# A change to a kernel

A Trainium2 kernel in raw Bass. Each change is traced through the code before it is run; then its result is given, and at the end why.

## The inputs

From the reference program:

~~~python
D_MODEL = 1024
BATCH = 1
SEQ = 512
DEPTH = 2
MEM_LEN = 256
N_EVEN = (DEPTH + 1) // 2
N_ODD = DEPTH // 2
MIX_WIDTH = D_MODEL
EPS = 1e-6
Q_BLOCK = 128
HGRN_DIM = 128
HGRN_WIDTH = MIX_WIDTH // 2
HGRN_HEADS = HGRN_WIDTH // HGRN_DIM
HGRN_CHUNK = 64
DIFF_WIDTH = MIX_WIDTH - HGRN_WIDTH
DIFF_HEADS = 4
DIFF_V_DIM = DIFF_WIDTH // DIFF_HEADS
DIFF_QK_DIM = DIFF_V_DIM // 2
FOX_WIDTH = MIX_WIDTH // 2
FOX_HEADS = 8
FOX_DIM = FOX_WIDTH // FOX_HEADS
CONV_CH = MIX_WIDTH - FOX_WIDTH
CONV_WIDTH = 31
XATTN_HEADS = 4
XATTN_DIM = D_MODEL // XATTN_HEADS
D_FF = 2816
EVEN_IN = 4 * HGRN_WIDTH + 3 * DIFF_WIDTH
EVEN_SPLITS = [HGRN_WIDTH, 2 * HGRN_WIDTH, 3 * HGRN_WIDTH, 4 * HGRN_WIDTH,
               4 * HGRN_WIDTH + DIFF_WIDTH, 4 * HGRN_WIDTH + 2 * DIFF_WIDTH]
ODD_IN = 3 * FOX_WIDTH + FOX_HEADS + 2 * CONV_CH
ODD_SPLITS = [FOX_WIDTH, 2 * FOX_WIDTH, 3 * FOX_WIDTH, 3 * FOX_WIDTH + FOX_HEADS,
              3 * FOX_WIDTH + FOX_HEADS + CONV_CH]
~~~

The reference program's inputs, by name, type and shape:

~~~text
x: float32 [1, 512, 1024]
mem: float32 [1, 256, 1024]
ffn_norm_pre: float32 [2, 2, 1024]
ffn_norm_post: float32 [2, 2, 1024]
ffn_w_gate: float32 [2, 2, 1024, 2816]
ffn_w_up: float32 [2, 2, 1024, 2816]
ffn_w_down: float32 [2, 2, 2816, 1024]
mix_norm_pre: float32 [2, 1024]
mix_norm_post: float32 [2, 1024]
even_w_in: float32 [1, 1024, 3584]
even_w_out: float32 [1, 1024, 1024]
hgrn_lb_logits: float32 [1, 512]
hgrn_norm_g: float32 [1, 512]
diff_lambda: float32 [1, 4, 64]
diff_norm_g: float32 [1, 512]
odd_w_in: float32 [1, 1024, 2568]
odd_w_out: float32 [1, 1024, 1024]
fox_f_bias: float32 [1, 8]
conv_w: float32 [1, 31, 512]
conv_b: float32 [1, 512]
conv_ln_g: float32 [1, 512]
conv_ln_b: float32 [1, 512]
xattn_norm_pre: float32 [2, 1024]
xattn_norm_post: float32 [2, 1024]
mem_norm_g: float32 [2, 1024]
xattn_w_q: float32 [2, 1024, 1024]
xattn_w_kv: float32 [2, 1024, 2048]
xattn_w_o: float32 [2, 1024, 1024]
~~~

## The kernel

This version passes the check below. Parts that the changes do not touch are left out, as marked.

~~~python
import math
from collections import Counter
import numpy as np
import concourse.bass as bass
from concourse import mybir
D = 1024
SEQ = 512
MEM = 256
FF = 2816
DEPTH = 2
assert (DEPTH + 1) // 2 == 1
P = 128
KT = D // P
TT = SEQ // P
MT = MEM // P
# ... lines 16 to 23 left out
HALF = SEQ // 2
# ... lines 25 to 30 left out
MEM_G, HGRN_G, DIFF_G, CONV_B, LN_G, LN_B, CONV_TAPS = 64, 80, 84, 88, 92, 96, 100
# ... lines 32 to 49 left out
ODD_COLS = [("d_g", 2056), ("c_f", 1536), ("d_a", 1544), ("c_q", 0), ("c_k", 512), ("c_v", 1024)]
# ... lines 51 to 55 left out
def build(nc, A, out):
    f32, f32r, bf16, i8 = mybir.dt.float32, mybir.dt.float32r, mybir.dt.bfloat16, mybir.dt.int8
    ALU, ACT, AX = mybir.AluOpType, mybir.ActivationFunctionType, mybir.AxisListType
    MUL, ADD, SUB = ALU.mult, ALU.add, ALU.subtract
# ... lines 60 to 69 left out
    NB = 4 * SEQ
# ... lines 71 to 87 left out
    ident = place("ident", [P, P])
# ... lines 89 to 112 left out
    mem_in = place("mem_in", [P, MT, D], f32, ring_at)
# ... lines 114 to 143 left out
    UN = CONV_T * (U0 + SEQ)
# ... lines 145 to 155 left out
    m_hi = [place(f"m_hi{n}", [P, KT, MEM], f32r, c) for n, c in enumerate((x_at + NB * FLOAT, y_at + NB * FLOAT))]
    m_lo = [place("m_lo0", [P, KT, MEM], f32r, x_at + 3 * NB * FLOAT), place("m_lo1", [P, KT, MEM], f32r, memT_at)]
    x_k = [place(f"x_k{n}", [P, KT, MEM], f32, at(c)) for n, c in enumerate((2 * NB, UN + 5 * NB + 3072))]
    x_v = [place(f"x_v{n}", [P, MT, D], f32, at(c)) for n, c in enumerate((4 * NB, UN))]
    x_q = [place(f"x_q{n}", [P, KT, SEQ], f32, at(c)) for n, c in enumerate((5 * NB, UN + NB))]
    x_probs = [even_probs, (place("x_probs1", [P, 2, 2, SEQ], f32, at(9216)),
                            place("x_probsT1", [P, 2 * TT, P], f32, at(11264)))]
    PS = nc.alloc_psum_tensor("ps", [P, 8, 512], f32)
    flat = lambda t: t.rearrange("p a b -> p (a b)")
    blocks_of = lambda b0, b1: PS[:, b0:b1, :].rearrange("p a (b j) -> p (a b) j", j=P)
    def sem(name):
        return nc.alloc_semaphore(name)
    x_loaded = [sem("first_half_loaded"), sem("second_half_loaded")]
    mem_loaded, rows_loaded, rest_loaded, small_loaded, stored = map(sem, (
        "mem_loaded", "rows_loaded", "rest_loaded", "small_loaded", "stored"))
    raw_full = [sem(f"raw_full{i}") for i in range(RAW_SLOTS)]
    hi_made, lo_made, pieces_used = map(sem, ("hi_made", "lo_made", "pieces_used"))
    bank_free = [sem("even_banks_free"), sem("odd_banks_free")]
    vector_step, scalar_step, pool_step = map(sem, ("vector_step", "scalar_step", "pool_step"))
    consts_ready, tables_ready, vec_ready, rest_ready, mem_squared, mem_scaled, memT_ready, lam_exp = map(sem, (
        "consts_ready", "tables_ready", "vec_ready", "rest_ready", "mem_squared", "mem_scaled", "memT_ready", "lam_exp"))
    transposed, x_transposed, post_gain_loaded, post_gain_used = map(sem, (
        "transposed", "x_transposed", "post_gain_loaded", "post_gain_used"))
    h_ready, xhi_ready, xlo_ready, m_hi_ready, m_lo_ready = map(sem, (
        "h_ready", "xhi_ready", "xlo_ready", "m_hi_ready", "m_lo_ready"))
    h_squared, ring_squared, ring_summed = map(sem, ("h_squared", "ring_squared", "ring_summed"))
    var_ready, rstd_ready, rstd_in_split, mean_ready, spread_ready, spread_used = map(sem, (
        "var_ready", "rstd_ready", "rstd_in_split", "mean_ready", "spread_ready", "spread_used"))
    gate_scaled, up_scaled, gate_silu, product_ready, mid_hi_ready, mid_lo_ready = map(sem, (
        "gate_scaled", "up_scaled", "gate_silu", "product_ready", "mid_hi_ready", "mid_lo_ready"))
    tile_done, y_ready, y_squared, proj_ready, v_ready, y_mixed = map(sem, (
        "tile_done", "y_ready", "y_squared", "proj_ready", "v_ready", "y_mixed"))
    scores_ready, negmax_ready, exp_done, probs_ready = map(sem, (
        "scores_ready", "negmax_ready", "exp_done", "probs_ready"))
# ... lines 190 to 195 stand in the diff
        "decay_ready", "cross_ready", "cross_scores", "cross_copied", "cum_ready", "cum_hi_ready", "cum_lo_ready"))
    sigmoid_ready, conv_ready, conv_added, conv_summed, conv_centred, conv_scaled = map(sem, (
        "sigmoid_ready", "conv_ready", "conv_added", "conv_summed", "conv_centred", "conv_scaled"))
    y_silu, cv_scaled = sem("y_silu"), sem("cv_scaled")
    STAGES = stages()
    SQUARES_AT = [5, 9, 13]
    SPREAD_AT = [1, 2, 3, 4, 6, 10, 14]
    SCALED_AT = [n + 2 for n in SPREAD_AT]
    HI_AT = [n + 1 for n in SCALED_AT[:4]]
    ADDED = 4
    TOKENS = [slice(0, HALF), slice(HALF, SEQ)]
# ... lines 207 to 213 left out
    def group_pieces(kind, g, n, arg=None):
# ... lines 215 to 221 left out
    def from_h(kind, arg):
        return kind in ("even_in", "odd_in", "xq") or (kind == "gate_up" and arg[1] == 0)
    def gain_of(kind, l, arg):
        return {"even_in": MIX_PRE, "odd_in": MIX_PRE, "xq": X_PRE}[kind] + l * KT if kind != "gate_up" else \
            FFN_PRE + (2 * l + arg[0]) * KT
    def ends_sublayer(kind, arg):
        return kind in ("mix_out", "xo") or (kind == "down" and arg[1] == 1)
# ... lines 229 to 236 left out
    def tile(t):
        return slice(t * P, (t + 1) * P)
    def columns(g):
        return slice(g * GC, (g + 1) * GC)
    piece_gain = []
    for kind, l, arg, ng, n in STAGES:
        for g in range(ng):
            for i in range(group_pieces(kind, g, n, arg)):
# ... lines 245 to 247 left out
                piece_gain.append(None if not gated else [first + k for k in range(KT)] if wide else
# ... lines 249 to 252 left out
    class Engine:
        def __init__(self, eng, chain):
            self.eng, self.chain = eng, chain
            self.made, self.seen, self.last = Counter(), Counter(), None
            self.piece = self.group = 0
        def run(self, ins, s=None, n=1):
            s = self.chain if s is None else s
            self.made[s.name] += n
            ins.then_inc(s, n)
            self.last = (s, self.made[s.name])
        def own(self):
            self.eng.wait_ge(*self.last)
        def await_(self, s, n=1):
            self.seen[s.name] += n
            self.eng.wait_ge(s, self.seen[s.name])
# ... lines 268 to 278 left out
    def _(sp):
        def load_x(half):
            sp.dma_start(h[:, 2 * half:2 * half + 2, :],
                         A["x"][0][half * HALF:(half + 1) * HALF].rearrange("(t p) d -> p t d", p=P)).then_inc(x_loaded[half], 16)
# ... lines 283 to 294 left out
        def load(base, g, halves):
# ... lines 296 to 298 left out
            for dst, src in halves(slot):
                sp.dma_start(dst, src).then_inc(raw_full[slot], 16)
        def two_rows(w, k0, c0):
# ... lines 302 to 311 left out
        def four_rows(w, k0, c0):
            def halves(slot):
                dst = raw[:, slot].rearrange("p a (b n) -> p (a b) n", n=256)
# ... lines 315 to 318 left out
        def forget_rows(w, c0):
            def halves(slot):
                dst = raw[:, slot].rearrange("p a (b n) -> p (a b) n", n=P)
# ... lines 322 to 326 left out
        for kind, l, arg, ng, np_ in STAGES:
# ... lines 328 to 348 left out
            for g in range(ng):
                for n_piece in range(group_pieces(kind, g, np_, arg)):
# ... lines 351 to 361 left out
                    elif kind == "odd_in":
                        name, c0 = ODD_COLS[g]
# ... lines 364 to 379 left out
        for n, (t, c0, c1) in enumerate(parts):
            sp.wait_ge(h_ready, TT * (ended - 1) + n + 1)
            sp.dma_start(out[0, t * P:(t + 1) * P, c0:c1], h[:, t, c0:c1]).then_inc(stored, 16)
        sp.wait_ge(stored, 16 * len(parts))
    @block.gpsimd
    def _(pool):
        E = Engine(pool, pool_step)
# ... lines 387 to 397 left out
        def power(n, c0=0, to=rstd, of=var):
# ... lines 399 to 429 left out
        for kind, l, arg, ng, np_ in STAGES:
# ... lines 431 to 436 left out
            if kind == "gate_up":
                def multiply(n):
                    pool.wait_ge(gate_silu, n)
                    pool.wait_ge(up_scaled, n)
                    g.tensor_tensor(up[:], gate[:], up[:], MUL).then_inc(product_ready, 1)
# ... lines 442 to 471 left out
    def _(act):
        E = Engine(act, scalar_step)
        a = nc.scalar.activation
        def split(n):
# ... lines 476 to 479 left out
            if gains is None:
                a(flat(whi[:, slot]), flat(raw[:, slot]), ACT.Copy).then_inc(hi_made, 1)
# ... lines 482 to 490 left out
        def open_hi(t, bank, bs=(0, 1)):
# ... lines 492 to 549 left out
        def square_into_ring(src):
# ... lines 551 to 553 left out
            dst = ring[:, n % 4, :]
            if len(src.shape) == 3:
                dst = dst.rearrange("p (a n) -> p a n", n=HALF)
            E.run(a(dst, src, ACT.Square), ring_squared)
        def input_hi(k, ready=None):
            if ready is not None:
                E.await_(ready)
            E.run(a(xhi[:, k, :], y[:, k, :], ACT.Copy), xhi_ready)
# ... lines 562 to 573 left out
        def memory_input(l, ks=range(KT)):
            for k in ks:
                E.run(a(m_hi[l % 2][:, k, :], memT[:, k, :], ACT.Copy,
                        scale=vec[:, MEM_G + l * KT + k:MEM_G + l * KT + k + 1]), m_hi_ready)
        def exponents_of(nk_of, probs):
            t0 = E.seen[probsT_ready.name]
            def exponents(i):
                E.await_(negmax_ready)
                if i >= 2:
                    act.wait_ge(probsT_ready, t0 + i - 1)
                nk = nk_of(i)
                for m in range(2):
                    E.run(a(probs[:, i % 2, m, 0:nk], PS[:, 2 * (i % 2) + m, 0:nk], ACT.Exp,
                            bias=negmax[:, i % 2, m:m + 1],
                            accum_out=rowsum[:, i % 2, m:m + 1]), exp_done)
# ... lines 589 to 598 left out
        def attention(n_steps, n_blocks, o_copy, exponents, probsT, meanwhile=None, kv_layer=None, started=False,
                      kv_at=range(KV_PIECES), normalize=None, y_parts=0):
            base = E.piece
            o0 = E.seen[o_ready.name]
            for i in range(n_steps + 2):
                if i < n_steps and (i >= 2 or not started):
                    exponents(i)
                if kv_layer is not None and i - 1 in kv_at:
                    split(base + kv_at.index(i - 1) + LOOKAHEAD)
                if i >= 2:
                    E.await_(o_ready)
                    dst, src = o_copy(i - 2)
                    E.run(a(dst, src, ACT.Copy), o_copied)
                if 1 <= i <= n_steps:
                    E.await_(probsT_ready)
                    if i >= 2:
                        act.wait_ge(o_ready, o0 + i - 1)
                    n = n_blocks(i - 1)
                    E.run(a(probsT[:, 0:n, :], blocks_of(4, 6)[:, 0:n, :], ACT.Copy), probsT_copied)
                if normalize is not None and 2 <= i < n_steps:
                    normalize(i)
                if kv_layer is not None and i - 1 in kv_at and kv_at.index(i - 1) % 2 == 1:
                    n = kv_at.index(i - 1)
                    act.wait_ge(pieces_used, base + n + 1 + SPLIT_SLOTS)
                    copy_kv(kv_layer, n // 2)
                if i >= TT + 2 and (i - TT - 2) % TT == 0 and (i - TT - 2) // TT < y_parts:
                    E.own()
                    input_hi((i - TT - 2) // TT)
                if meanwhile is not None:
                    meanwhile(i)
            if kv_layer is not None:
                E.piece += len(kv_at)
# ... lines 631 to 663 left out
        for n_stage, (kind, l, arg, ng, np_) in enumerate(STAGES):
# ... lines 665 to 668 left out
            if kind == "gate_up":
                for g in range(ng):
# ... lines 671 to 679 left out
                    a(mid_hi[:, 2 * g:2 * g + 2, :], up[:], ACT.Copy).then_inc(mid_hi_ready, 1)
# ... lines 681 to 684 left out
            for g in range(straight(kind, ng)):
# ... lines 686 to 689 left out
                for kp in range(3 if arg == "late_kv" else 0, group_pieces(kind, g, np_, arg)):
# ... lines 691 to 696 left out
                    if kind == "xq" and g == 1 and kp >= 2:
                        if kp == 2:
                            exponents = exponents_of(lambda i: MEM, x_probs[l % 2][0])
# ... lines 700 to 702 left out
                    if column_name(kind, g) == "c_v":
                        if kp == 2:
                            exponents = exponents_of(lambda i: (i % TT + 1) * P, fox_probs[0])
# ... lines 706 to 715 left out
                elif name in TOKEN_MAJOR:
                    dst = {"a_i": a_v, "b_v": b_v, "c_v": c_v}[name]
                    E.group_done()
                    for t in range(TT):
                        if name == "c_v" and t % 2:
                            continue
                        E.run(a(dst[:, t, :], PS[:, bank + t, :], ACT.Copy, scale=rstd_in[:, t:t + 1]), v_ready)
# ... lines 723 to 725 left out
                else:
                    E.await_(proj_ready)
                    if name == "a_f":
                        E.run(a(a_k[:], a_b[:], ACT.Sigmoid, scale=-1.0))
                    elif name == "a_g":
                        E.run(a(a_g[:], a_g[:], ACT.Silu))
                    elif name == "d_g":
                        E.run(a(sg[:], sg[:], ACT.Sigmoid), sigmoid_ready)
                    elif name == "c_f":
                        E.run(a(c_z[:, 1, :], c_z[:, 0, :], ACT.Abs))
                        E.own()
                        E.run(a(c_z[:, 1, :], c_z[:, 1, :], ACT.Exp, scale=-1.0))
# ... lines 738 to 740 left out
                        E.run(a(cum_hi[:], c_z[:, 0, :], ACT.Copy), cum_hi_ready)
                E.group += 1
            if kind == "even_in":
# ... lines 744 to 764 left out
                E.await_(proj_ready, 2)
                for t in range(TT):
                    E.run(a(b_v[:, t, :], PS[:, b_bank + t, :], ACT.Copy, scale=rstd_in[:, t:t + 1]), v_ready)
                E.release_banks()
                E.group += 1
                def copy_cross(pair):
                    E.await_(cross_scores)
                    for n in range(2):
                        E.run(a(cross[:, CROSS_SLOT[2 * pair + n], 0:6, :],
                                blocks_of(3 * pair, 3 * pair + 3)[:, 6 * n:6 * n + 6, :], ACT.Copy), cross_copied)
                def copy_o(hd):
                    E.await_(o_ready)
                    E.run(a(y[:, hd, :], PS[:, O_BANK[hd], :], ACT.Copy), o_copied)
                    E.own()
                    square_into_ring(y[:, hd, :])
                exponents = exponents_of(lambda i: (i % TT + 1) * P, even_probs[0])
# ... lines 781 to 783 left out
                memory_input(l, range(4, KT))
                exponents(0)
                copy_o(0)
                copy_o(1)
                exponents(1)
                copy_o(2)
                copy_o(3)
                def meanwhile(i):
# ... lines 792 to 794 left out
                    if i in HI_AT:
                        input_hi(HI_AT.index(i), y_mixed)
                attention(16, lambda i: i % TT + 1,
                          lambda i: (y[:, 4 + i // TT, i % TT * P:(i % TT + 1) * P], PS[:, 6, 0:P]),
                          exponents, even_probs[1], meanwhile, l, True)
                E.group_done()
                for k in range(len(HI_AT), KT):
                    input_hi(k, y_mixed)
            if kind == "odd_in":
                E.group_done()
                attention(16, lambda i: 2 * (i % TT + 1),
                          lambda i: (y[:, i // TT, i % TT * P:(i % TT + 1) * P], PS[:, 6, 0:P]),
                          exponents, fox_probs[1], None, l, True, FOX_KV_AT, normalize_fox, 3)
                E.group_done()
                E.own()
                input_hi(3)
                split_next()
                for c in range(CONV_T):
                    E.await_(conv_centred)
                    square_into_ring(conv[:, c, :])
                split_next()
                split_next()
                for c in range(CONV_T):
                    E.await_(conv_scaled)
                    E.run(a(conv[:, c, :], conv[:, c, :], ACT.Silu, scale=vec[:, LN_G + c:LN_G + c + 1],
                            bias=vec[:, LN_B + c:LN_B + c + 1]), y_silu)
                    E.own()
                    E.run(a(xhi[:, 4 + c, :], conv[:, c, :], ACT.Copy), xhi_ready)
# ... lines 823 to 832 stand in the diff
    @block.vector
    def _(dve):
        E = Engine(dve, vector_step)
        v = nc.vector
        def split(n):
            slot = n % RAW_SLOTS
            dve.wait_ge(hi_made, n + 1)
            gains = piece_gain[n]
            if gains is None:
                v.tensor_tensor(flat(wlo[:, slot]), flat(raw[:, slot]), flat(whi[:, slot]).bitcast(f32),
# ... lines 843 to 845 left out
            for k, c in enumerate(gains):
                last = v.scalar_tensor_tensor(out=lo[:, k, :], in0=full[:, k, :], scalar=vec[:, c:c + 1],
                                              in1=hi[:, k, :].bitcast(f32), op0=MUL, op1=SUB)
# ... lines 849 to 853 left out
        def variance(src, n, cols):
            E.run(v.tensor_scalar(var[:, 0:cols], src, 1.0 / n, EPS, MUL, ADD), var_ready)
# ... lines 856 to 859 left out
        def input_lo(k, src=None):
            E.await_(xhi_ready)
            E.run(v.tensor_tensor(xlo[:, k, :], y[:, k, :] if src is None else src, xhi[:, k, :].bitcast(f32), SUB),
                  xlo_ready)
        def open_lo(t, bank, bs=(0, 1)):
# ... lines 865 to 876 left out
        def memory_lo(l, ks=range(KT)):
            for k in ks:
                E.await_(m_hi_ready)
                c = MEM_G + l * KT + k
                E.run(v.scalar_tensor_tensor(out=m_lo[l % 2][:, k, :], in0=memT[:, k, :], scalar=vec[:, c:c + 1],
                                             in1=m_hi[l % 2][:, k, :].bitcast(f32), op0=MUL, op1=SUB), m_lo_ready)
        ended = [0]
        def close_sublayer(kind, n, n_stage):
# ... lines 885 to 894 left out
            def gained(t, g, bank):
                y_tile = y_rows[:, t, columns(g)]
                src = y_tile if kind == "down" else PS[:, bank + t, :]
                E.run(v.tensor_tensor(y_tile, src, post_gain[:, columns(g)], MUL),
# ... lines 899 to 922 left out
            def update(t, made, parts=1):
                dve.wait_ge(*made)
                E.await_(rstd_ready)
                for n_part in range(parts):
                    part = h[:, t, n_part * D // parts:(n_part + 1) * D // parts]
                    E.run(v.scalar_tensor_tensor(out=part, in0=y_rows[:, t, n_part * D // parts:(n_part + 1) * D // parts],
                                                 scalar=rstd[:, t:t + 1], in1=part, op0=MUL, op1=ADD), h_ready)
# ... lines 930 to 975 left out
        def softmax_of(nk_of, differential, probs, reciprocal_only=False):
            def maximum(i):
# ... lines 978 to 980 left out
            def normalize(i):
                j, nk = i % 2, nk_of(i)
                E.await_(exp_done, 2)
                E.run(v.reciprocal(recip[:, j, :], rowsum[:, j, :]), recip_ready if reciprocal_only else None)
                if reciprocal_only:
                    return
                E.own()
                p0, p1 = probs[:, j, 0, 0:nk], probs[:, j, 1, 0:nk]
                if differential:
                    E.run(v.tensor_scalar(p1, p1, recip[:, j, 1:2], lam[:, 6:7], MUL, MUL))
                    E.own()
                    E.run(v.scalar_tensor_tensor(out=p0, in0=p0, scalar=recip[:, j, 0:1], in1=p1,
                                                 op0=MUL, op1=ADD), probs_ready)
                else:
                    E.run(v.tensor_scalar(p0, p0, recip[:, j, 0:1], None, MUL), probs_ready)
                    E.run(v.tensor_scalar(p1, p1, recip[:, j, 1:2], None, MUL), probs_ready)
            return maximum, normalize
        def attention(n_steps, maximum, normalize, differential, meanwhile=None, with_kv=False, started=False,
                      kv_at=range(KV_PIECES), y_parts=0, recip_first=False):
            for i in range(2 if started else 0, n_steps + 1):
                if recip_first and i >= 3:
                    normalize(i - 1)
                if i < n_steps:
                    maximum(i)
                if i >= 1 and not recip_first:
                    normalize(i - 1)
                if meanwhile is not None:
                    meanwhile(i)
                for done in (0, 1) if started and i == 2 else (i - 1,):
                    if with_kv and done in kv_at:
                        split(E.piece + LOOKAHEAD + kv_at.index(done))
                if i >= TT + 3 and (i - TT - 3) % TT == 0 and (i - TT - 3) // TT < y_parts:
                    input_lo((i - TT - 3) // TT)
            if with_kv:
                E.piece += len(kv_at)
# ... lines 1016 to 1037 left out
        def memory_scale():
            E.seen[rstd_ready.name] += 1
            dve.wait_ge(rstd_ready, E.seen[rstd_ready.name])
            for t in range(MT):
                E.run(v.tensor_scalar(mem_in[:, t, :], mem_in[:, t, :], rstd[:, 8 + t:9 + t], None, MUL), mem_scaled)
# ... lines 1043 to 1045 left out
        def conv_steps():
            last = [None] * CONV_T
            for pair in range(0, CONV_T, 2):
                for w, c in ((w, pair + n) for w in range(CONV_W) for n in range(2)):
                    tap = vec[:, CONV_TAPS + CONV_T * w + c:CONV_TAPS + CONV_T * w + c + 1]
                    if w == 0:
                        E.run(v.tensor_scalar(conv[:, c, :], u[:, c, 0:SEQ], tap,
                                              vec[:, CONV_B + c:CONV_B + c + 1], MUL, ADD))
                    else:
                        dve.wait_ge(*last[c])
                        E.run(v.scalar_tensor_tensor(out=conv[:, c, :], in0=u[:, c, w:w + SEQ], scalar=tap,
                                                     in1=conv[:, c, :], op0=MUL, op1=ADD),
# ... lines 1058 to 1064 left out
        E.run(v.tensor_copy(ident_r[:], ident[:]))
# ... lines 1066 to 1078 left out
        for n_stage, (kind, l, arg, ng, np_) in enumerate(STAGES):
# ... lines 1080 to 1082 left out
            if kind == "gate_up":
                for g in range(ng):
# ... lines 1085 to 1105 left out
                    rows_scale = rsb[:].unsqueeze(1).broadcast_to([P, 2, SEQ])
                    v.tensor_tensor(gate[:], PS[:, bank:bank + 2, :], rows_scale, MUL).then_inc(gate_scaled, 1)
                    if mids > 1:
                        dve.wait_ge(mid_lo_ready, mids - 1)
                    v.tensor_tensor(up[:], PS[:, bank + 2:bank + 4, :], rows_scale, MUL).then_inc(up_scaled, 1)
# ... lines 1111 to 1121 left out
            if kind == "even_in":
                E.await_(tables_ready)
                E.run(v.tensor_copy(head_sel[:], head_sel_f[:]))
                E.run(v.tensor_scalar(alibi[:], position[:], slope[:, 0:1], None, MUL))
                E.own()
            for g in range(straight(kind, ng)):
# ... lines 1128 to 1132 left out
                for kp in range(3 if arg == "late_kv" else 0, group_pieces(kind, g, np_, arg)):
# ... lines 1134 to 1136 left out
                        split_next()
                    if stats and (g, kp) == (0, 1):
                        input_spread(other)
                    if kind == "xq" and g == 1 and kp == 2:
                        maximum, normalize = softmax_of(lambda i: MEM, False, x_probs[l % 2][0])
                        maximum(0)
                    if name == "c_v" and kp == 2:
                        maximum, normalize = softmax_of(lambda i: (i % TT + 1) * P, False, fox_probs[0], True)
                        maximum(0)
# ... lines 1146 to 1151 stand in the diff
                        E.await_(sigmoid_ready)
                        E.run(v.tensor_tensor(sg[:], sg[:], rsb[:].unsqueeze(1).broadcast_to([P, 4, SEQ]), MUL))
                        E.own()
                    if kind == "odd_in" and g >= 3:
                        convolve(5 if g < 4 else 4)
                    if name == "c_v" and kp == 3:
                        normalize(1)
                    if name == "a_g":
                        if kp == 0:
# ... lines 1161 to 1165 left out
                        for t in range(TT):
                            tok = slice(t * P, (t + 1) * P)
                            E.run(v.tensor_tensor_scan(a_b[:, kp, tok], ones[:], logf[:, kp, tok], 0.0, MUL, ADD))
# ... lines 1169 to 1175 left out
                elif name == "c_v":
                    E.group_done()
                    for t in range(1, TT, 2):
                        E.run(v.tensor_scalar(c_v[:, t, :], PS[:, bank + t, :], rstd_in[:, t:t + 1], None, MUL),
                              cv_scaled)
                elif name in TOKEN_MAJOR:
                    pass
                elif name == "c_f":
                    E.group_done()
                    E.run(v.tensor_tensor(c_z[:, 0, :], PS[0:FOX_HEADS, bank, :], rsb[0:FOX_HEADS, :], MUL))
                    E.release_banks()
                    E.run(v.tensor_scalar(c_z[:, 0, :], c_z[:, 0, :], fbias[:, 0:1], None, ADD), proj_ready)
# ... lines 1188 to 1191 left out
                    E.run(v.tensor_tensor_scan(c_z[:, 2, :], ones[0:FOX_HEADS, 0:1].broadcast_to([FOX_HEADS, SEQ]),
                                               c_z[:, 0, :], 0.0, MUL, ADD))
                    E.own()
                    E.run(v.tensor_scalar(c_z[:, 0, :], c_z[:, 2, :], -1.0, None, MUL), cum_ready)
                    E.await_(cum_hi_ready)
                    E.run(v.tensor_tensor(cum_lo[:], c_z[:, 0, :], cum_hi[:].bitcast(f32), SUB), cum_lo_ready)
                else:
                    E.group_done()
                    dst = {"a_f": a_b, "a_q": a_q, "a_g": a_g, "d_g": sg, "c_q": c_q, "c_k": c_k}.get(name)
                    dst = dst[:] if dst is not None else u[:, :, U0:] if name == "d_a" else \
                        x_q[l % 2][:, 4 * g:4 * g + 4, :]
                    scale = {"c_q": 0.125}.get(name, 0.0625 if kind == "xq" else None)
# ... lines 1204 to 1209 stand in the diff
                    E.release_banks()
                    if name == "d_a":
                        E.own()
                E.group += 1
            if kind == "even_in":
                E.run(v.memset(scoresT[:], 0.0))
                base, done = E.piece, LOOKAHEAD
                b_bank = 4 * (E.group % 2)
                level_bank = 4 - b_bank
                def split_to(done, n):
# ... lines 1220 to 1222 left out
                def b_group(dst, bank, scale):
                    E.piece += 4
                    E.group_done()
                    E.run(v.scalar_tensor_tensor(out=dst[:], in0=PS[:, bank:bank + 4, :], scalar=scale,
                                                 in1=rsb[:].unsqueeze(1).broadcast_to([P, 4, SEQ]), op0=MUL, op1=MUL),
                          proj_ready)
# ... lines 1229 to 1244 left out
                def level_mul(n):
# ... lines 1246 to 1250 left out
                    E.run(v.tensor_tensor(dl, dl, kl, MUL))
                    E.run(v.tensor_tensor(dr, dr, qr, MUL), level_ready)
                def level_merge(n):
                    for half in range(2):
                        E.await_(level_scores)
                        if n:
                            dve.wait_ge(level_merged, 2 * n - 1 + half)
                        bank = level_bank + 2 * half
                        E.run(v.copy_predicated(scoresT[:, 8 * half:8 * half + 8, :],
                                                level_mask[:, n, :].unsqueeze(1).broadcast_to([P, 8, P]),
                                                blocks_of(bank, bank + 2)), level_merged)
                n_levels = len(LEVELS)
                level_sub(0)
                for n in range(n_levels + 1):
# ... lines 1265 to 1271 left out
                    for m, dst, scale in ((4, b_q, 0.125), (8, b_k, 1.0)):
                        if b_pieces(n) >= m > b_pieces(n - 1):
                            b_group(dst, b_bank, scale)
# ... lines 1275 to 1279 left out
                E.run(v.tensor_tensor(lv[:, 0, :], lv[:, 0, :], flat(a_q[:]), MUL))
                E.run(v.tensor_tensor(lv[:, 1, :], lv[:, 1, :], flat(a_k[:]), MUL))
                E.own()
                kd = lv[:, 1, :].rearrange("p (h t j) -> p h t j", t=TT, j=P)
                for J in range(2):
                    E.run(v.tensor_tensor(kd2[:, :, J, :], kd[:, :, J, :],
                                          tile_decay[:, :, J + 1:J + 2].broadcast_to([P, 4, P]), MUL))
                E.own()
                E.run(v.tensor_tensor(kd3[:], kd2[:, :, 0, :], tile_decay[:, :, 2:3].broadcast_to([P, 4, P]), MUL),
# ... lines 1289 to 1293 left out
                def scale_head(k, bank):
                    E.await_(spread_ready)
                    E.run(v.tensor_tensor(y[:, k, :], y[:, k, :], PS[:, bank, :], MUL), head_scaled)
                    E.own()
                    if k < 4:
                        E.run(v.scalar_tensor_tensor(out=y[:, k, :], in0=y[:, k, :],
                                                     scalar=vec[:, HGRN_G + k:HGRN_G + k + 1],
                                                     in1=a_g[:, k, :], op0=MUL, op1=MUL), y_mixed)
                    else:
                        E.run(v.tensor_scalar(y[:, k, :], y[:, k, :], vec[:, DIFF_G + k - 4:DIFF_G + k - 3],
                                              None, MUL), y_mixed)
                def meanwhile(i):
                    if i == 0:
                        memory_lo(l, range(4, KT))
# ... lines 1308 to 1315 left out
                    if i - 1 in HI_AT:
                        input_lo(HI_AT.index(i - 1))
                memory_lo(l, range(0, 4))
                attention(16, *softmax_of(lambda i: (i % TT + 1) * P, True, even_probs[0]), True, meanwhile, True)
                E.group_done()
                for k in range(len(HI_AT), 7):
                    input_lo(k)
# ... lines 1323 to 1325 left out
                E.seen[rstd_ready.name] += 5
                scale_head(7, other + 1)
                input_lo(7)
            if kind == "odd_in":
                E.group_done()
                attention(16, maximum, normalize, False, lambda i: convolve(3 if i < 3 else 5), True, True, FOX_KV_AT, 3,
                          True)
                E.group_done()
                input_lo(3)
# ... lines 1335 to 1338 left out
                E.run(v.tensor_scalar(var[:, 0:TT], PS[:, other, 0:TT], 1.0 / (CONV_T * P), None, MUL), mean_ready)
# ... lines 1340 to 1342 left out
                split_next()
                E.await_(ring_summed, 4)
                variance(PS[:, other, TT:2 * TT], CONV_T * P, TT)
                E.seen[rstd_ready.name] += 1
                split_next()
                E.await_(spread_ready)
                for c in range(CONV_T):
                    E.run(v.tensor_tensor(conv[:, c, :], conv[:, c, :], PS[:, other + 2, :], MUL), conv_scaled)
                dve.wait_ge(pieces_used, E.piece + 1 + SPLIT_SLOTS)
# ... lines 1352 to 1360 stand in the diff
        E = Engine(pe, None)
        mm = nc.tensor.matmul
        def three(out_ap, lh, ll, rh, rl, start, stop, skip_group_check=False):
            mm(out_ap, lh, rl, start=start, stop=False, skip_group_check=skip_group_check)
            mm(out_ap, ll, rh, start=False, stop=False, skip_group_check=skip_group_check)
            return mm(out_ap, lh, rh, start=False, stop=stop, skip_group_check=skip_group_check)
        def kv_piece(l, base, i):
            g, kp = divmod(i, 2)
            weights(base + i)
            if kp == 0:
                if g == KV_GROUPS - 1 and l % 2:
                    pass
                elif g:
                    E.await_(kv_copied)
                else:
                    E.seen[m_lo_ready.name] += KT
                    pe.wait_ge(m_lo_ready, E.seen[m_lo_ready.name])
            slot = (base + i) % SPLIT_SLOTS
            wh, wl = [t[:, slot].rearrange("p a (b n) -> p (a b) n", n=256) for t in (whi, wlo)]
            for j in range(4):
                k = 4 * kp + j
                for c in range(2):
                    cols = slice(c * P, (c + 1) * P)
# ... lines 1384 to 1387 left out
                    last = three(PS[:, 7, c * 256:(c + 1) * 256], *parts, k == 0 and c == 0, k == KT - 1 and c == 1,
                                 skip_group_check=True)
            last.then_inc(pieces_used, 1)
        def spread(bank, c0=0, fresh=True, src=rstd, ready=rstd_ready):
            if fresh:
                E.await_(ready)
            for t in range(TT):
                last = mm(PS[:, bank, t * P:(t + 1) * P], src[:, c0 + t:c0 + t + 1].broadcast_to([P, P]), ident[:],
                          start=True, stop=True)
            E.run(last, spread_ready)
        def input_spread(bank):
            E.await_(rstd_in_split)
            for t in range(TT):
                for part in (rstd_in_hi, rstd_in_lo):
                    last = mm(PS[:, bank, t * P:(t + 1) * P], part[:, t:t + 1].broadcast_to([P, P]), ident_r[:],
                              start=part is rstd_in_hi, stop=part is rstd_in_lo)
            E.run(last, spread_ready)
        def column_sums(bank, c0, tile, start, stop):
            for t in range(TT):
                last = mm(PS[:, bank, c0 + t:c0 + t + 1], tile[:, t * P:(t + 1) * P], ones[:, 0:1],
                          start=start and t == 0, stop=stop and t == TT - 1, skip_group_check=True)
            return last
        def square_sums(bank, c0):
            E.await_(ring_squared)
            E.run(column_sums(bank, c0, ring[:, E.made[ring_summed.name] % 4, :], True, True), ring_summed)
# ... lines 1413 to 1420 left out
        def wait_banks(group):
            wait_evicted(group)
            wait_read(group)
        def x_units(t, bank, bs=(0, 1)):
            for b in bs:
                for k in range(4):
                    last = T(x_unit(bank, t, b)[:, k, :], h[:, t, (4 * b + k) * P:(4 * b + k + 1) * P], ident[:])
# ... lines 1428 to 1457 left out
        def first_group(ended):
            base, bank, other = E.piece, 4 * (E.group % 2), 4 * ((E.group + 1) % 2)
            ready = E.seen[xlo_ready.name] - 2 * TT
            whole = 3 if ended else 4
            def piece(kp, toks, start=False, stop=False):
                slot = (base + kp) % SPLIT_SLOTS
                for i in range(PK):
                    k = PK * kp + i
                    for c in range(4):
                        cols = slice(c * P, (c + 1) * P)
# ... lines 1468 to 1494 left out
        def scores_of(qk):
            e0 = E.seen[exp_done.name]
            def scores(i):
                if i >= 2:
                    pe.wait_ge(exp_done, e0 + 2 * (i - 1))
                E.run(qk(i), scores_ready)
            return scores
        def attention(n_steps, scores, blocks, pv, buffers=fox_probs, meanwhile=None, kv_layer=None, kv_started=False,
                      kv_at=range(KV_PIECES)):
            probs, _ = buffers
            e0 = E.seen[exp_done.name]
            c0, o0 = E.seen[probsT_copied.name], E.seen[o_copied.name]
            for i in range(n_steps):
                bl = blocks(i)
                E.await_(probs_ready, len({m for m, _ in bl}))
                if i >= 1:
                    pe.wait_ge(probsT_copied, c0 + i)
                for n, (m, kt) in enumerate(bl):
                    last = nc.tensor.transpose(blocks_of(4, 6)[:, n, :], probs[:, i % 2, m, kt * P:(kt + 1) * P],
                                               ident[:])
                E.run(last, probsT_ready)
                if i + 2 < n_steps:
                    scores(i + 2)
                if meanwhile is not None:
                    meanwhile(i)
                if kv_layer is not None and i in kv_at and (i > 0 or not kv_started):
                    kv_piece(kv_layer, E.piece, kv_at.index(i))
                pe.wait_ge(probsT_copied, c0 + i + 1)
                n_banks = 1 if kv_layer is not None else 2
                if i >= n_banks:
                    pe.wait_ge(o_copied, o0 + i + 1 - n_banks)
                E.run(pv(i, PS[:, 6 + i % n_banks, :]), o_ready)
            if kv_layer is not None:
                E.piece += len(kv_at)
                E.await_(kv_copied)
            E.seen[exp_done.name] = e0 + 2 * n_steps
            E.seen[probsT_copied.name] = c0 + n_steps
            E.seen[o_copied.name] = o0 + n_steps
            pe.wait_ge(exp_done, e0 + 2 * n_steps)
            pe.wait_ge(o_copied, o0 + n_steps)
        def weights(base, g=0):
            pe.wait_ge(lo_made, base + 1 + RAW_SLOTS + 4 * g)
        def feature_major(slot, kp, n_kp, bank, src_hi, src_lo, k_of, n=SEQ):
# ... lines 1538 to 1567 left out
        def memory_columns(bank):
            E.await_(mem_scaled, MT)
# ... lines 1570 to 1581 left out
        for n_stage, (kind, l, arg, ng, np_) in enumerate(STAGES):
# ... lines 1583 to 1625 left out
            for g in range(straight(kind, ng)):
                wait_banks(E.group)
                if kind == "mix_out" and g == 1:
                    pe.wait_ge(*((head_scaled, KT) if l % 2 == 0 else (conv_scaled, CONV_T)))
# ... lines 1630 to 1651 left out
                for n_piece in range(n_kp):
# ... lines 1653 to 1664 left out
                    else:
                        pe.wait_ge(xlo_ready, x_ready + (KT if name == "c_f" else 2 * kp + 2))
# ... lines 1667 to 1671 left out
                    if kind == "xq" and g == 1 and kp == 1:
# ... lines 1673 to 1681 left out
                        scores = scores_of(memory_scores)
                    if name == "c_v" and kp == 1:
# ... lines 1684 to 1699 left out
                        scores = scores_of(forget_scores)
# ... lines 1701 to 1714 left out
            if kind == "even_in":
# ... lines 1716 to 1729 left out
                for n in range(len(LEVELS) + 1):
# ... lines 1731 to 1737 left out
                    for half in range(2):
                        if n >= 1:
                            pe.wait_ge(level_merged, 2 * n - 1 + half)
                        for b in range(8 * half, 8 * half + 8):
                            tok = slice(b * P, (b + 1) * P)
                            lhs, rhs = (lv[:, n % 2, tok],) * 2 if n < len(LEVELS) else \
                                (flat(a_k[:])[:, tok], flat(a_q[:])[:, tok])
                            last = mm(blocks_of(level_bank, level_bank + 4)[:, b, :], lhs, rhs, start=True, stop=True)
# ... lines 1746 to 1754 left out
                def cross_products(pair):
                    kd = lv[:, 1, :].rearrange("p (h t j) -> p h t j", t=TT, j=P)
                    for hd in (2 * pair, 2 * pair + 1):
                        for n, (i, j) in enumerate(CROSS):
                            key = kd[:, hd, j, :] if i - j == 1 else kd2[:, hd, j, :] if i - j == 2 else kd3[:, hd, :]
                            last = mm(blocks_of(3 * pair, 3 * pair + 3)[:, 6 * (hd % 2) + n, :], key,
                                      lv[:, 0, hd * SEQ + i * P:hd * SEQ + (i + 1) * P], start=True, stop=True)
                    E.run(last, cross_scores)
                def head_output(hd):
                    for i in range(TT):
                        terms = [(cross[:, CROSS_SLOT[hd], n, :], j) for n, (ii, j) in enumerate(CROSS) if ii == i]
                        terms.append((scoresT[:, 4 * hd + i, :], i))
                        for n, (s, j) in enumerate(terms):
                            last = mm(PS[:, O_BANK[hd], i * P:(i + 1) * P], a_v[:, j, hd * P:(hd + 1) * P], s,
                                      start=n == 0, stop=n == len(terms) - 1)
                    E.run(last, o_ready)
                def qk(i):
# ... lines 1772 to 1774 left out
                    for m, o in enumerate(maps):
                        r = slice(64 * m, 64 * m + 64)
                        mm(o[:, 0:nk], b_q[r, hd, qb * P:nk], b_k[r, hd, 0:nk], start=True, stop=False)
                    for o in maps:
                        mm(o[:, 0:nk], head_sel[0:4, hd, :], alibi[:, 0:nk], start=False, stop=False)
                    for o in maps:
                        last = mm(o[:, qb * P:nk], ident_bf[:], causal_neg[:], start=False, stop=True)
                    return last
                def pv(i, o):
                    hd, qb = i // TT, i % TT
                    for kt in range(qb + 1):
                        last = mm(o[:, 0:P], b_v[:, kt, hd * P:(hd + 1) * P], even_probs[1][:, kt, :],
                                  start=kt == 0, stop=kt == qb)
                    return last
# ... lines 1789 to 1800 left out
                scores = scores_of(qk)
# ... lines 1802 to 1806 left out
                scores(0)
# ... lines 1808 to 1810 left out
                scores(1)
                head_output(2)
                head_output(3)
                E.await_(o_copied, 2)
                kv_piece(l, E.piece, 0)
                E.await_(o_copied, 2)
                attention(16, scores, lambda i: [(0, kt) for kt in range(i % TT + 1)], pv, even_probs, meanwhile, l, True)
            if kind == "odd_in":
                def pv(i, o):
                    pair, qb = i // TT, i % TT
                    for m in range(2):
                        c = (2 * pair + m) * 64
                        for kt in range(qb + 1):
                            last = mm(o[64 * m:64 * m + 64, 0:P], c_v[:, kt, c:c + 64],
                                      fox_probs[1][:, m * (qb + 1) + kt, :], start=kt == 0, stop=kt == qb)
                    return last
                scores(2)
                wait_banks(E.group + 1)
                attention(16, lambda i: scores(i) if i > 2 else None,
                          lambda i: [(m, kt) for m in range(2) for kt in range(i % TT + 1)], pv, kv_layer=l, kv_at=FOX_KV_AT)
            if kind == "xq":
                def pv(i, o):
                    pair = i // TT
                    for m in range(2):
                        for half in range(2):
# ... lines 1836 to 1848 stand in the diff
          "diff_norm_g", "odd_w_in", "odd_w_out", "fox_f_bias", "conv_w", "conv_b", "conv_ln_g", "conv_ln_b",
          "xattn_norm_pre", "xattn_norm_post", "mem_norm_g", "xattn_w_q", "xattn_w_kv", "xattn_w_o"]
def kernel(**inputs):
    import concourse.bacc as bacc
    from concourse.bass_utils import run_bass_kernel_spmd
    nc = bacc.Bacc("TRN2", target_bir_lowering=False, num_devices=1)
    arrays, tensors = {}, {}
    for name in INPUTS:
        a = np.ascontiguousarray(inputs[name])
# ... lines 1858 to 1863 left out
~~~

## The check

Each version is built for the chip and then run in the instruction-level simulator with its race detector on. The run must end, and the outputs must be finite and agree with the reference within bounds. A version can fail by a data race, a semaphore race, a deadlock, NaN or inf, wrong values, a read of memory that it has not written, or a refusal by the build. The simulator fills memory that was never written with NaN and refuses most reads of bytes that still belong to an earlier tile.

## Change 1, to the kernel above

~~~diff
--- before.py
+++ after.py
@@ -190,6 +190,7 @@
     probsT_ready, probsT_copied, o_ready, o_copied = map(sem, (
         "probsT_ready", "probsT_copied", "o_ready", "o_copied"))
     head_scaled, kv_copied, recip_ready = sem("head_scaled"), sem("kv_copied"), sem("recip_ready")
+    half_read = sem("half_read")
     softplus_ready, level_diff, level_exp, level_ready, level_scores, level_merged = map(sem, (
         "softplus_ready", "level_diff", "level_exp", "level_ready", "level_scores", "level_merged"))
     decay_ready, cross_ready, cross_scores, cross_copied, cum_ready, cum_hi_ready, cum_lo_ready = map(sem, (
@@ -823,10 +824,28 @@
                 act.wait_ge(pieces_used, E.piece + 1 + SPLIT_SLOTS)
                 copy_kv(l, KV_GROUPS - 1)
             if kind == "xq":
-                attention(8, lambda i: 2 * MT,
-                          lambda i: (y[:, 4 * (i // TT):4 * (i // TT) + 4, i % TT * P:(i % TT + 1) * P],
-                                     PS[:, 6 + i % 2, :].rearrange("p (a j) -> p a j", j=P)),
-                          exponents, x_probs[l % 2][1], lambda i: input_hi(i - TT - 2) if i >= TT + 2 else None, None, True)
+                o0 = E.seen[o_ready.name]
+                def copy_output(i):
+                    E.await_(o_ready)
+                    E.run(a(y[:, 4 * (i // TT):4 * (i // TT) + 4, i % TT * P:(i % TT + 1) * P],
+                            PS[:, 6 + i % 2, :].rearrange("p (a j) -> p a j", j=P), ACT.Copy), o_copied)
+                for i in range(8):
+                    E.await_(probsT_ready)
+                    if i >= 2:
+                        act.wait_ge(o_ready, o0 + i - 1)
+                    E.run(a(x_probs[l % 2][1][:, 4 * (i % 2):4 * (i % 2) + 4, :], blocks_of(4, 6)[:, 4 * (i % 2):4 * (i % 2) + 4, :],
+                            ACT.Copy), probsT_copied)
+                    if i + 2 < 8:
+                        exponents(i + 2)
+                    if i >= 1:
+                        copy_output(i - 1)
+                    if i == TT:
+                        first_half_copied = E.last
+                    if i >= TT + 1:
+                        act.wait_ge(*first_half_copied)
+                        input_hi(i - TT - 1)
+                input_hi(3)
+                copy_output(7)
                 E.own()
                 for k in range(4, KT):
                     input_hi(k)
@@ -1146,6 +1165,8 @@
                     if (kind == "xq" and g == 1 or name == "c_v") and kp == 3:
                         maximum(1)
                         normalize(0)
+                    if kind == "xq" and g == 1 and kp == 3:
+                        normalize(1)
                     if name == "d_a":
                         memory_lo(l, range(2 * kp, 2 * kp + 2))
                     if name == "d_a" and kp == 1:
@@ -1204,6 +1225,12 @@
                     rows_scale = rsb[:].unsqueeze(1).broadcast_to([P, 4, SEQ]) if name != "d_a" else sg[:]
                     if scale is None:
                         E.run(v.tensor_tensor(dst, PS[:, bank:bank + 4, :], rows_scale, MUL), proj_ready)
+                    elif kind == "xq" and g == 1:
+                        for half in range(2):
+                            n = slice(2 * half, 2 * half + 2)
+                            E.run(v.scalar_tensor_tensor(out=dst[:, n, :], in0=PS[:, bank + 2 * half:bank + 2 * half + 2, :],
+                                                         scalar=scale, in1=rows_scale[:, n, :], op0=MUL, op1=MUL),
+                                  proj_ready if half else half_read)
                     else:
                         E.run(v.scalar_tensor_tensor(out=dst, in0=PS[:, bank:bank + 4, :], scalar=scale,
                                                      in1=rows_scale, op0=MUL, op1=MUL), proj_ready)
@@ -1352,9 +1379,8 @@
                 for k in range(4, KT):
                     input_lo(k, conv[:, k - 4, :])
             if kind == "xq":
-                attention(8, maximum, normalize, False, lambda i: input_lo(i - TT - 3) if i >= TT + 3 else None,
-                          started=True)
-                for k in range(2, KT):
+                attention(8, maximum, normalize, False, started=True, recip_first=True)
+                for k in range(KT):
                     input_lo(k)
     @block.tensor
     def _(pe):
@@ -1836,13 +1862,39 @@
                             n = 2 * m + half
                             c = (4 * pair + n) * P
                             for kt in range(MT):
-                                last = mm(o[:, n * P:(n + 1) * P], x_v[l % 2][:, kt, c:c + P], x_probs[l % 2][1][:, 2 * m + kt, :],
+                                last = mm(o[:, n * P:(n + 1) * P], x_v[l % 2][:, kt, c:c + P],
+                                          x_probs[l % 2][1][:, 4 * (i % 2) + 2 * m + kt, :],
                                           start=kt == 0, stop=kt == MT - 1)
                     return last
+                e0, c0, o0 = E.seen[exp_done.name], E.seen[probsT_copied.name], E.seen[o_copied.name]
+                def transpose_probs(i):
+                    E.await_(probs_ready, 2)
+                    if i >= 2:
+                        pe.wait_ge(probsT_copied, c0 + i - 1)
+                    for m in range(2):
+                        for kt in range(MT):
+                            last = nc.tensor.transpose(PS[:, 4 + i % 2, (2 * m + kt) * P:(2 * m + kt + 1) * P],
+                                                       x_probs[l % 2][0][:, i % 2, m, kt * P:(kt + 1) * P], ident[:])
+                    E.run(last, probsT_ready)
                 scores(2)
-                wait_banks(E.group + 1)
-                attention(8, lambda i: scores(i) if i > 2 else None,
-                          lambda i: [(m, kt) for m in range(2) for kt in range(MT)], pv, x_probs[l % 2])
+                E.await_(half_read)
+                transpose_probs(0)
+                for i in range(8):
+                    if i == 0:
+                        wait_banks(E.group + 1)
+                    if i + 1 < 8:
+                        transpose_probs(i + 1)
+                    if i + 3 < 8:
+                        scores(i + 3)
+                    pe.wait_ge(probsT_copied, c0 + i + 1)
+                    if i >= 2:
+                        pe.wait_ge(o_copied, o0 + i - 1)
+                    E.run(pv(i, PS[:, 6 + i % 2, :]), o_ready)
+                E.seen[exp_done.name] = e0 + 16
+                E.seen[probsT_copied.name] = c0 + 8
+                E.seen[o_copied.name] = o0 + 8
+                pe.wait_ge(exp_done, e0 + 16)
+                pe.wait_ge(o_copied, o0 + 8)
     block_ctx.__exit__(None, None, None)
 INPUTS = ["x", "mem", "ffn_norm_pre", "ffn_norm_post", "ffn_w_gate", "ffn_w_up", "ffn_w_down",
           "mix_norm_pre", "mix_norm_post", "even_w_in", "even_w_out", "hgrn_norm_g", "diff_lambda",
~~~

### Trace

1. The hunks, in order.
   - Semaphore `half_read` is added.
   - ACT, xq: the `attention` call becomes an explicit loop over 8 steps. It uses `x_probs[l % 2][1]` blocks `4*(i%2)` to `4*(i%2)+3`, PSUM banks 4+i%2 and 6+i%2, and `probsT_ready`, `probsT_copied`, `o_ready`, `o_copied`, `xhi_ready`.
   - DVE, xq g=1 kp=3: `normalize(1)` is added.
   - DVE, xq g=1 eviction: split in two, the first half raising `half_read`, the second `proj_ready`.
   - DVE, xq tail: `recip_first=True`, and all eight `input_lo` come after the loop.
   - PE: `pv` reads the new probsT slot; `transpose_probs` and an explicit loop replace `attention`.

2. Banks of the eviction. Do banks 4 and 5 belong to the half that `half_read` frees? Scores steps 0 and 1 live in `PS[:, 2*(i%2)+m]`, banks 0 to 3, and are consumed while g=1 is still accumulating (DVE calls `maximum(0)` at kp 2). Group g=1 therefore has `bank` = 4. Half 0 reads banks 4:6 and half 1 reads 6:8. Scale is 0.0625, so the new `elif` is taken. Each half is [P,2,512] with one PSUM input; the output slice, PSUM slice and `rows_scale[:, n, :]` agree in shape. `proj_ready` still rises once per group, and the last `E.run` before `release_banks()` is still the `proj_ready` one.

3. PE start. `scores(2)` waits for `exp_done` e0+2, then `E.await_(half_read)` takes one count per xq stage, matching one increment. `transpose_probs(0)` writes bank 4 while DVE may be reading banks 6 and 7. The Trainium skill's PSUM page makes a collision a matter of bank and quadrant, so these are apart. `wait_banks(E.group + 1)` runs before the transposes into bank 5 and before pv(0) in bank 6, so the old gate still precedes the second half's banks.

4. Does `scores(4)` read x_q rows 4 to 7 too early? It is now issued at i=1, after the `wait_banks` at i=0; formerly it also came after that call. Rows 4 and 5 are additionally covered by `half_read`. For rows 6 and 7 the gate remains the bank release following the whole eviction; its body is left out, but pv(0) and the old loop rest on the same release of banks 6 and 7.

5. DVE order with `recip_first`. In the loop from i=2: `maximum(2)`; i=3: `normalize(2)`, `maximum(3)`; up to i=8: `normalize(7)`. With `normalize(0)` and `normalize(1)` at kp 3, each step is normalized once, 16 `probs_ready` in all, and PE awaits 2 for each of 8 steps. `maximum(i)` rewrites `negmax[i%2]` after `normalize(i-2)` has awaited that step's two `exp_done`, so ACT has finished reading it. Could `normalize(1)` stall at kp 3? It needs exponents(1), which needs `maximum(1)`, called before it at kp 3, and no transpose since i<2. The ACT call line is left out, but the old started loop skips steps 0 and 1, so both calls are in the kp loop; the DVE split of kp 3 precedes the normalization.

6. Probs slots. `exponents(2)` overwrites slot 0 after `probsT_ready` t0+1, that is transpose 0 done; `exponents(7)` waits t0+6, transpose 5 done, slot 1. `rowsum` of that slot was read before that step's `probs_ready`, which precedes the transpose.

7. PSUM transposes and probsT. Transpose i writes bank 4+i%2 after `probsT_copied` c0+i-1: at i=2, copy 0; at i=7, copy 5. ACT reads `blocks_of(4, 6)[:, 4*(i%2):...]`, i.e. bank 4+i%2 exactly, after its count i+1 of `probsT_ready`. ACT overwrites probsT slot i%2 after `o_ready` o0+i-1: at i=2 pv(0), at i=7 pv(5). pv(i) waits `probsT_copied` c0+i+1. All slots have two holders and a distance of two.

8. Output banks. pv(i) writes bank 6+i%2 after `o_copied` o0+i-1: at i=2, copy_output(0); at i=7, copy_output(5). Each of the four output column blocks finishes its kt sum before the next `start=True`, so clearing bits over the bank harms no open sum.

9. Is there a cycle? First trip: half_read leads to transpose 0, ACT copy 0, exponents(2) (negmax 2 comes from scores(2), already issued), then `normalize(2)`. PE meanwhile does transpose 1 (probs from kp 3), scores(3) (exp_done e0+4 from steps 0 and 1), pv(0). At i=1 transpose 2 needs normalize(2), which needs only ACT trip 0. scores(4) needs e0+6, exponents(2), also trip 0. Middle, PE i=4: transpose 5 needs exponents(5), ACT trip 3; scores(7) needs e0+12, exponents 0 to 5; copy 4 needs transpose 4 from PE i=3 and pv(2). ACT trip 4 then calls exponents(6), needing `maximum(6)` after `normalize(5)`, and scores(6), issued at PE i=3; then copy_output(3), pv(3), before PE i=4. Last: PE i=7 needs copy 7, which needs transpose 7 from PE i=6 and pv(5); copy_output(5) was at ACT trip 6. No edge points forward.

10. Inputs of xo. Steps 0 to 3 fill y[:, 0:4]. At ACT i=4 copy_output(3) is the last run, so `first_half_copied` is its `o_copied` value. input_hi(0), (1), (2) come at i=5, 6, 7 after that wait, (3) after the loop. copy_output(7), then `E.own()`, precede k=4 to 7. DVE's `input_lo(k)` awaits one `xhi_ready` each in that order; removing the interleaved ones drops no wait, and nothing in ACT's loop depends on `xlo_ready`. PE's reads of xhi by the xq projection precede pv in program order, and matmuls complete in that order on TensorE per the Trainium skill's page, so `o_ready` covers overwriting it.

11. Removed block's counters. PE sets seen values of exp_done +16, probsT_copied +8, o_copied +8 and waits on the ends, as the removed call did. ACT awaits 8 `probsT_ready`, 8 `o_ready` and negmax for steps 2 to 7; the totals are unchanged.

12. Space of probsT blocks 4 to 7. `x_probsT1` is `[P, 2 * TT, P]`, 8 blocks, floats 11264 to 12288 on its `at` scale. x_q1 is UN+2048 to UN+6144 and x_k1 starts at UN+13312. The U0 line is left out, but a 31-tap convolution suggests about 30 leading columns, UN near 2170; then neither meets the probsT range. For layer 0 the tuple is `even_probs`, whose declaration is left out; whether it has 8 blocks, and what lies beside it, is not shown.

13. Weighing. The orderings close on every printed edge. The riskiest new access is transpose 0 in bank 4 before the whole group is released, closed by `E.await_(half_read)` after the half eviction of banks 4:6. The remaining exposure is the unseen extent of `even_probs[1]`, which no printed line convicts. The forecast is that the version passes.

Verdict before the run: it passes the check (chance of passing: 77 in 100).

### Result

The version passed the check. It also gave the right result on a Trainium2 chip.

## Why change 1 passed

A near version failed with a data race:

~~~text
RaceCondition: Single-core race (core 0)
READ(y_50) without proper synchronization with prior op WRITE(y_50) which is Activation instruction #439, but this READ is only synchronized with Activation instructions through #438.
Prior Instruction I-3019 : ACT Activation wait:S[o_ready]>=24 out=[dt.float32@y_50_set+384:[[4096, 128], [512, 4], [1, 128]]] in=[dt.float32@ps_set+3584:[[4096, 128], [1, 512]], 0, 1, 0] func=ActivationFunctionType.Copy  update:S[o_copied]++1
Current Instruction I-3029 : ACT Activation out=[dt.float32r@xhi_52_set:[[4096, 128], [1, 512]]] in=[dt.float32@y_50_set:[[4096, 128], [1, 512]], 0, 1, 0] func=ActivationFunctionType.Copy  update:S[xhi_ready]++1
~~~

From that version to this one:

~~~diff
--- before.py
+++ after.py
@@ -840,5 +840,8 @@
                     if i >= 1:
                         copy_output(i - 1)
+                    if i == TT:
+                        first_half_copied = E.last
                     if i >= TT + 1:
+                        act.wait_ge(*first_half_copied)
                         input_hi(i - TT - 1)
                 input_hi(3)
~~~

The riskiest place is the new ACT loop. `input_hi(0)` at i=5 reads all of `y[:, 0, :]`, whose last 128 tokens `copy_output(3)` wrote on the same engine at i=4. Queue order does not close that: the checker wants a wait, and the Trainium skill's VectorE page reports that AWS's compiler treats a same-engine read after a write as needing a semaphore.

`first_half_copied = E.last`, taken at i=4 directly after `copy_output(3)`, holds that copy's `o_copied` value. `act.wait_ge(*first_half_copied)` stands before every `input_hi(i - TT - 1)`.

The near version lacks exactly those lines. Its message names I-3019, which reads `ps_set+3584` (bank 7, as 6+3%2) and writes `y_50_set+384`, so it is `copy_output(3)`. I-3029 reads `y_50_set+0`, so it is `input_hi(0)`. The read was ordered only through #438, one short of the copy.

In the kernel before the change an indirect chain covered this. ACT's probsT copy at i=6 waited for transpose 5, which PE issued after `pe.wait_ge(probsT_copied, c0 + i)`, that is after probsT copy 4, and probsT copy 4 followed output copy 3 on ACT. With two transpose banks the wait became `c0 + i - 1`, and the copies were reordered, so the explicit wait is needed. The rule comes from the message and the skill page.

The trace in hindsight. The forecast was right. Step 10 decided it: it identified `copy_output(3)` as the last run at i=4, placed the wait before `input_hi` 0 to 2, and covered 4 to 7 by `E.own()`. Step 12 rested on a guessed U0 and on the left-out declaration of `even_probs`. Step 4 rested on the left-out body behind `wait_banks`, and step 5 on a left-out ACT call line. The pass settles for the simulator the doubt over the size of `even_probs[1]`, and the reported right result covers the chip run.

To carry over. When an attention loop is unrolled and its transposes are double-buffered, check that each same-engine read of copied outputs still has a wait reaching the last copy, because the old single-bank handshake may have supplied it indirectly.
